# A change to a kernel

A Trainium2 kernel in Tile for eight cores. Each change is traced through the code before it is run; then its result is given, and at the end why.

## The inputs

From the reference program:

~~~python
D_MODEL = 1024
BATCH = 1
SEQ = 2048
DEPTH = 1
CHUNK = 64
QBLOCK = 128
HEAD_DIM = 64
MIX_WIDTH = D_MODEL
A_HEADS = 4
A_WIDTH = A_HEADS * 2 * HEAD_DIM
B_HEADS = 8
B_WIDTH = B_HEADS * HEAD_DIM
IN_WIDTH = 6 * 512
D_FF = ((8 * D_MODEL // 3 + 255) // 256) * 256
PLE_DIM = 256
ROPE_THETA = 10000.0
LN_EPS = 1e-5
DEEPNORM_ALPHA = (2.0 * DEPTH) ** 0.25
DEEPNORM_BETA = (8.0 * DEPTH) ** -0.25
kernel_name = "hymba_diff_stickbreak_deepnorm_encoder"
_first_inputs = setup_float32
_narrow_inputs = setup_float32
~~~

The reference program's inputs, by name, type and shape, before any split over the cores:

~~~text
x: bfloat16 [1, 2048, 1024]
p: bfloat16 [1, 1, 2048, 256]
ln_emb_g: bfloat16 [1024]
ln_emb_b: bfloat16 [1024]
w_in: bfloat16 [1, 1024, 3072]
lam_q1: bfloat16 [1, 64]
lam_k1: bfloat16 [1, 64]
lam_q2: bfloat16 [1, 64]
lam_k2: bfloat16 [1, 64]
subln_g: bfloat16 [1, 128]
w_out: bfloat16 [1, 1024, 1024]
ln1_g: bfloat16 [1, 1024]
ln1_b: bfloat16 [1, 1024]
w_ffn_gate: bfloat16 [1, 1024, 2816]
w_ffn_up: bfloat16 [1, 1024, 2816]
w_ffn_down: bfloat16 [1, 2816, 1024]
ln2_g: bfloat16 [1, 1024]
ln2_b: bfloat16 [1, 1024]
w_ple_gate: bfloat16 [1, 1024, 1024]
b_ple_gate: bfloat16 [1, 1024]
w_ple_proj: bfloat16 [1, 256, 1024]
ln3_g: bfloat16 [1, 1024]
ln3_b: bfloat16 [1, 1024]
~~~

## The kernel

This version passes the check below.

~~~python
import numpy as np
import ml_dtypes
from concourse import mybir
import concourse.bass as bass
BF = mybir.dt.bfloat16
F16 = mybir.dt.float16
F32 = mybir.dt.float32
ACT = mybir.ActivationFunctionType
ALU = mybir.AluOpType
AX = mybir.AxisListType
ENG = mybir.EngineType
ALPHA = 2.0 ** 0.25
EPS = 1e-5
GROUPS = [list(range(8))]
NEG = -1e30
def input_shard_spec():
    return {}
def _consts():
    P = 128
    ident = np.eye(P)
    rot = np.zeros((P, P))
    for d in range(32):
        rot[64 + d + 32, 64 + d] = -1.0
        rot[64 + d, 64 + d + 32] = 1.0
    kk, qq = np.meshgrid(np.arange(P), np.arange(P), indexing="ij")
    strict = np.where(kk >= qq, NEG, 0.0)
    mq = np.zeros((P, P))
    mq[64, 0:64] = NEG
    mk = np.zeros((P, P))
    mk[64, 64:128] = 1.0
    cb = np.concatenate([ident, rot, strict, mq, mk], axis=1).astype(ml_dtypes.bfloat16)
    ntri = np.where(kk >= qq, -1.0, 0.0)
    sel = np.zeros((16, 16))
    for b in range(16):
        sel[b, 0:b] = 1.0
    ch = np.concatenate([ntri, np.broadcast_to(sel.reshape(1, -1), (P, 256))], axis=1).astype(np.float16)
    ksel = np.zeros((64, 2048))
    for b in range(16):
        ksel[b, b * 128:(b + 1) * 128] = -1.0
        ksel[32 + b, b * 128:(b + 1) * 128] = -1.0
    inv = (1.0 / (np.float32(10000.0) ** (np.arange(0, 64, 2, dtype=np.float32) / np.float32(64)))).astype(np.float32)
    ang = np.arange(2048, dtype=np.float32)[:, None] * inv[None, :]
    ang = np.concatenate([ang, ang], axis=-1).T
    cs = np.stack([np.cos(ang), np.sin(ang)], axis=1)
    return cb, ch, ksel.astype(ml_dtypes.bfloat16), cs.astype(ml_dtypes.bfloat16)
def _merge(*gens):
    state = [[g, n, 0] for g, n in gens]
    while state:
        s = min(state, key=lambda s: (s[2] + 0.5) / s[1])
        try:
            next(s[0])
            s[2] += 1
        except StopIteration:
            state.remove(s)
def _run(gen):
    for _ in gen:
        pass
def kernel(tc, ins, outs):
    nc = tc.nc
    with tc.manual_schedule(engines={ENG.PE, ENG.Activation, ENG.DVE, ENG.Pool, ENG.SP}):
        _body(tc, nc, ins, outs[0])
def _body(tc, nc, ins, out):
    cb_np, ch_np, ks_np, cs_np = _consts()
    cb_d = nc.inline_tensor(cb_np, name="cst_b")
    ch_d = nc.inline_tensor(ch_np, name="cst_h")
    ks_d = nc.inline_tensor(ks_np, name="cst_ks")
    cs_d = nc.inline_tensor(cs_np, name="cst_cs")
    with (
        tc.sbuf_pool(name="cp", bufs=1) as cp,
        tc.sbuf_pool(name="sm", bufs=2) as sm,
        tc.sbuf_pool(name="wa", bufs=1, side="right") as wa,
        tc.psum_pool(name="pp", bufs=6) as pp,
        tc.psum_pool(name="pa", bufs=1) as pa,
    ):
        wb_cm = tc.sbuf_pool(name="wb", bufs=1, side="right")
        wb = wb_cm.__enter__()
        wk_cm = tc.sbuf_pool(name="wk", bufs=3, side="right")
        wk = wk_cm.__enter__()
        hp_cm = tc.sbuf_pool(name="hp", bufs=1, side="right")
        hp = hp_cm.__enter__()
        rp_cm = tc.sbuf_pool(name="rp", bufs=2, side="right")
        rp = rp_cm.__enter__()
        hq_cm = tc.sbuf_pool(name="hq", bufs=1)
        hq = hq_cm.__enter__()
        def bank():
            return pp.tile([128, 512], F32, name="s", tag="s")
        def bankb():
            return pp.tile([128, 8, 128], BF, name="sb", tag="s")
        def acc(j):
            return pa.tile([128, 512], F32, name=f"acc{j}")
        def load(t, src):
            nc.sync.dma_start(out=t, in_=src)
        def flat(name):
            return ins[name][0, :] if len(ins[name].shape) == 2 else ins[name][:]
        def bcast(t, name):
            load(t, flat(name).rearrange("(o n) -> o n", o=1).partition_broadcast(128))
            return t
        cb = cp.tile([128, 5, 128], BF, name="cb")
        nc.scalar.dma_start(out=cb[:].rearrange("p a b -> p (a b)"), in_=cb_d[:, :])
        ident, rotm, smask, mqm, mkm = (cb[:, i] for i in range(5))
        PN = (("ln_emb_g", 8), ("ln_emb_b", 8), ("ln1_g", 8), ("ln1_b", 8), ("ln2_g", 8), ("ln2_b", 8), ("subln_g", 1))
        pcb = cp.tile([128, 49], BF, name="pcb")
        pcf = cp.tile([128, 49], F32, name="pcf")
        cols = {}
        o = 0
        for n, w in PN:
            cols[n] = pcf[:, o:o + w]
            if o < 16:
                nc.scalar.dma_start(out=pcb[:, o:o + w], in_=flat(n).rearrange("(k p) -> p k", p=128))
            o += w
        pid = nc.sync.partition_id()
        xs = [hq.tile([128, 1024], BF, name=f"x{t}") for t in range(2)]
        for t in range(2):
            load(xs[t][:], ins["x"][0, bass.ds(pid * 128 + t * 1024, 128), :])
        wi = hp.tile([128, 8, 448], BF, name="wi")
        wv = ins["w_in"][0].rearrange("(k p) n -> p k n", p=128)
        for o, s, w in ((0, pid * 64 + 1536, 64), (64, pid * 64, 64), (128, pid * 64 + 2048, 64), (192, pid * 64 + 512, 64)):
            load(wi[:, :, o:o + w], wv[:, :, bass.ds(s, w)])
        K4 = wa.tile([128, 4, 2048], BF, name="K4")
        KA, KB, QA, QB = (K4[:, i] for i in range(4))
        cs = hq.tile([128, 2, 2048], BF, name="cs")
        ch = wb.tile([128, 384], F16, name="ch")
        ntri = ch[:, 0:128]
        mhalf = cp.tile([128, 4], F32, name="mhalf")
        nc.gpsimd.memset(mhalf[:], -0.5)
        warm = sm.tile([128, 1], F32, name="warm", bufs=1)
        nc.scalar.activation(warm[:], mhalf[:, 0:1], ACT.Softplus)
        dum = hq.tile([128, 512], BF, name="dum")
        nc.vector.memset(dum[:], 0.0)
        def spin(n):
            ps = bank()
            for _ in range(n):
                nc.tensor.matmul(ps[:], lhsT=dum[:, 0:128], rhs=dum[:], start=True, stop=True)
        def ln_stat(y, js, st):
            for j in js:
                nc.vector.bn_stats(out=st[:, j, :], in_=y[:, j * 512:(j + 1) * 512])
        def ln_rs(st):
            mv = sm.tile([128, 2], F32, name="mv")
            nc.vector.bn_aggr(out=mv[:], in_=st[:].rearrange("p a b -> p (a b)"))
            rs = sm.tile([128, 1], F32, name="rs")
            nc.gpsimd.tensor_scalar(out=rs[:], in0=mv[:, 1:2], scalar1=EPS, scalar2=None, op0=ALU.add)
            nc.gpsimd.tensor_tensor(out=rs[:], in0=rs[:], in1=mhalf[:, 0:1], op=ALU.pow)
            return mv, rs
        def ln_apply(y, mv, rs, pool, name):
            xh = pool.tile([128, 1024], BF, name=name)
            for j in range(2):
                sl = slice(j * 512, (j + 1) * 512)
                nc.vector.tensor_scalar(out=xh[:, sl], in0=y[:, sl], scalar1=mv[:, 0:1], scalar2=rs[:], op0=ALU.subtract, op1=ALU.mult)
            return xh
        def new_st():
            return sm.tile([128, 2, 6], F32, name="st")
        def transposed(xh, dsts, g, b):
            for h in range(2):
                ps = bankb()
                for k in range(4):
                    kt = h * 4 + k
                    nc.tensor.transpose(ps[:, k], xh[:, kt * 128:(kt + 1) * 128], ident)
                for k in range(4):
                    kt = h * 4 + k
                    if h == 0:
                        nc.vector.tensor_scalar(out=dsts[h][:, k, :], in0=ps[:, k], scalar1=g[:, kt:kt + 1], scalar2=b[:, kt:kt + 1], op0=ALU.mult, op1=ALU.add)
                    else:
                        nc.scalar.activation(dsts[h][:, k, :], ps[:, k], ACT.Identity, bias=b[:, kt:kt + 1], scale=g[:, kt:kt + 1])
        xhs, has, hos = [], [], []
        for t in range(2):
            hos.append([hq.tile([128, 4, 128], BF, name=f"ho{t}{h}") for h in range(2)])
            has.append([hp.tile([128, 8, 4, 128], BF, name=f"ha{t}{h}") for h in range(2)])
        def view(a):
            return a[:].rearrange("p r k f -> p r (k f)")
        spin(8)
        def after_send(ap):
            nc.gpsimd.memset(ap, 0.0)
        with tc.collective(replica_groups=GROUPS, shared_outs=[view(a) for h in has for a in h], sems=4) as cc:
            for t in range(2):
                st = new_st()
                ln_stat(xs[t], (0, 1), st)
                mv, rs = ln_rs(st)
                xhs.append(ln_apply(xs[t], mv, rs, hq, f"xh{t}"))
                if t == 0:
                    nc.vector.tensor_copy(pcf[:, 0:16], pcb[:, 0:16])
                transposed(xhs[t], hos[t], cols["ln_emb_g"], cols["ln_emb_b"])
                for h in range(2):
                    inc = cc.remote_dma_broadcast_einops(view(has[t][h]), hos[t][h][:].rearrange("p k f -> p (k f)"),
                                                         remote_sem=cc.sems[2 * t + h], repeat="R p f -> S p R f")
                spin(8)
                if t == 0:
                    after_send(cs[64:128, 0, 0:1])
                    after_send(wi[:, 0, 256:257])
            for i in range(4):
                cc.wait_inc(cc.sems[i], inc, acquire=[view(has[i // 2][i % 2])])
        for j in range(2):
            load(cs[64:128, j, 0:1024], cs_d[:, j, 0:1024])
        for o, s, w in ((256, pid * 64 + 2560, 64), (320, (pid // 2) * 128 + 1024, 128)):
            load(wi[:, :, o:o + w], wv[:, :, bass.ds(s, w)])
        after_send(cs[64:128, 0, 1024:1025])
        for j in range(2):
            load(cs[64:128, j, 1024:2048], cs_d[:, j, 1024:2048])
        after_send(KB[64:128, 0:1])
        load(KB[64:128, :], ks_d[:, :])
        load(ch[:], ch_d[:, :])
        o = 0
        for n, w in PN:
            if o >= 16:
                load(pcb[:, o:o + w], flat(n).rearrange("(k p) -> p k", p=128))
            o += w
        bcs = hq.tile([128, 2, 1024], BF, name="bcs")
        bcast(bcs[:, 0], "ln_emb_g")
        bcast(bcs[:, 1], "ln_emb_b")
        bc1 = cp.tile([128, 2, 1024], BF, name="bc1")
        bcast(bc1[:, 0], "ln1_g")
        bcast(bc1[:, 1], "ln1_b")
        lams = sm.tile([128, 4, 64], BF, name="lams", bufs=1)
        for i, n in enumerate(("lam_q1", "lam_k1", "lam_q2", "lam_k2")):
            load(lams[:, i], ins[n][0:1, :].partition_broadcast(128))
        nc.gpsimd.memset(KA[0:64, :], 0.0)
        nc.gpsimd.memset(KA[0:1, :], 1.0)
        c2 = wb.tile([128, 16, 128], BF, name="c2")
        nc.gpsimd.memset(c2[:], 0.0)
        V = wb.tile([128, 16, 193], BF, name="V")
        nc.gpsimd.memset(V[:, :, 192:193], 1.0)
        def resid(r, xh, g, b):
            nc.gpsimd.tensor_tensor(out=r[:], in0=xh[:], in1=g, op=ALU.mult)
            nc.gpsimd.tensor_tensor(out=r[:], in0=r[:], in1=b, op=ALU.add)
            return r
        hres = [cp.tile([128, 1024], BF, name=f"hres{t}") for t in range(2)]
        def qk_mm(ps, c, qk, kts):
            r0 = (c % 2) * 4
            for kt in kts:
                nc.tensor.matmul(ps[:], lhsT=wi[:, kt, qk * 128:qk * 128 + 128], rhs=has[c // 2][kt // 4][:, r0:r0 + 4, kt % 4, :],
                                 start=(kt == 0), stop=(kt == 7))
        def qk_out(ps, c, qk):
            sl = slice(c * 512, (c + 1) * 512)
            tmp = rp.tile([128, 512], BF, name="qkraw", bufs=4)
            nc.scalar.activation(tmp[:], ps[:], ACT.Copy, scale=0.125 if qk == 0 else 1.0)
            nc.gpsimd.tensor_copy((QB, KB)[qk][0:64, sl], tmp[0:64, :])
            t1 = rp.tile([128, 512], BF, name="ropet1")
            nc.vector.tensor_tensor(out=t1[64:128, :], in0=tmp[64:128, :], in1=cs[64:128, 0, sl], op=ALU.mult)
            return tmp, t1
        def qk_rope(tmp, t1, c, qk):
            sl = slice(c * 512, (c + 1) * 512)
            rp_ = bank()
            nc.tensor.matmul(rp_[:], lhsT=rotm, rhs=tmp[:], start=True, stop=True)
            t2 = rp.tile([128, 512], BF, name="ropet2")
            nc.vector.tensor_tensor(out=t2[64:128, :], in0=rp_[64:128, :], in1=cs[64:128, 1, sl], op=ALU.mult)
            nc.vector.tensor_tensor(out=(QA, KA)[qk][64:128, sl], in0=t1[64:128, :], in1=t2[64:128, :], op=ALU.add)
        def qk_second():
            late = []
            for c in (2, 3):
                for qk in range(2):
                    ps = acc(qk)
                    qk_mm(ps, c, qk, range(0, 4))
                    yield
                    qk_mm(ps, c, qk, range(4, 8))
                    late.append((*qk_out(ps, c, qk), c, qk))
                    if len(late) > 1:
                        qk_rope(*late.pop(0))
                    yield
            yield
            while late:
                qk_rope(*late.pop(0))
        def v_block(blk):
            t, r = blk // 8, blk % 8
            ps = acc(blk % 2)
            for kt in range(8):
                nc.tensor.matmul(ps[:, 0:192], lhsT=has[t][kt // 4][:, r, kt % 4, :], rhs=wi[:, kt, 256:448], start=(kt == 0), stop=(kt == 7))
            nc.scalar.activation(V[:, blk, 0:192], ps[:, 0:192], ACT.Copy)
        sps = [(wa if c == 3 else wb).tile([128, 4 * c + 4, 512], F16, name=f"sp{c}") for c in range(4)]
        mp = wb.tile([128, 16, 4], F32, name="mp")
        def pass1(c):
            nb = 4 * c + 4
            mx = [(4 * c + qi, pc) for qi in range(4) for pc in range(c + 1)]
            sp = sps[c]
            for b0 in range(0, nb, 2):
                post = []
                for b in (b0, b0 + 1):
                    i = b - 4 * c
                    off = max(0, i) * 128
                    z = bank()
                    nc.tensor.matmul(z[:, off:512], lhsT=KB[0:64, b * 128:(b + 1) * 128], rhs=QB[0:64, c * 512 + off:(c + 1) * 512], start=True, stop=True)
                    qb, pc = mx[b]
                    n = min(512, (qb + 1) * 128 - pc * 512)
                    s = bank()
                    diag = pc == qb // 4
                    nc.tensor.matmul(s[:, 0:n], lhsT=QA[64:128, qb * 128:(qb + 1) * 128], rhs=KA[64:128, pc * 512:pc * 512 + n], start=True, stop=not diag)
                    if diag:
                        nc.tensor.matmul(s[:, n - 128:n], lhsT=mqm[64:128, :], rhs=mkm[64:128, :], start=False, stop=True)
                    post.append((b, i, off, z, qb, pc, n, s))
                for b, i, off, z, qb, pc, n, s in post:
                    nc.scalar.activation(sp[:, b, off:512], z[:, off:512], ACT.Softplus)
                    if i >= 0:
                        nc.gpsimd.affine_select(out=sp[:, b, off:off + 128], in_=sp[:, b, off:off + 128], pattern=[[1, 128]],
                                                compare_op=ALU.is_gt, fill=0.0, base=0, channel_multiplier=-1)
                    nc.vector.tensor_reduce(out=mp[:, qb, pc:pc + 1], in_=s[:, 0:n], axis=AX.X, op=ALU.max)
                yield
        def carry(c):
            sp = sps[c]
            cps = bank()
            for qi in range(4):
                qb = 4 * c + qi
                b0 = min(1, qb)
                for b in range(b0, qb + 1):
                    nc.tensor.matmul(cps[:, qi * 16:qi * 16 + 16], lhsT=sp[:, b, qi * 128:(qi + 1) * 128],
                                     rhs=ch[:, 128 + b * 16:144 + b * 16], start=(b == b0), stop=(b == qb))
                if qi % 2:
                    yield
            m = sm.tile([128, 4], F32, name="mrow")
            cc_ = slice(4 * c, 4 * c + 4)
            nc.vector.tensor_reduce(out=m[:], in_=mp[:, cc_, 0:c + 1], axis=AX.X, op=ALU.max)
            nc.vector.tensor_scalar(out=c2[:, cc_, 0:1].rearrange("p a o -> p (a o)"), in0=m[:], scalar1=-1.0, scalar2=None, op0=ALU.mult)
            cv = cps[:, 0:64].rearrange("p (a m) -> p a m", m=16)
            nc.vector.tensor_copy(c2[:, cc_, 64:80], cv)
            nc.vector.tensor_tensor(out=c2[:, cc_, 96:112], in0=cv, in1=c2[:, cc_, 64:80], op=ALU.subtract)
            yield
            mt = bankb()
            for qi in range(4):
                nc.tensor.transpose(mt[:, qi], c2[:, 4 * c + qi], ident)
            sl = slice(c * 512, (c + 1) * 512)
            mtf = mt[:, 0:4].rearrange("p a b -> p (a b)")
            nc.vector.tensor_copy(QA[0:64, sl], mtf[0:64, :])
            nc.vector.tensor_copy(QB[64:128, sl], mtf[64:128, :])
            yield
        send = [wb.tile([128, 8, 192], BF, name=f"send{t}") for t in range(2)]
        recvb = [cp.tile([128, 8, 192], BF, name=f"recv{t}") for t in range(2)]
        pend = []
        accs = {}
        def pv():
            c, b, pT, aT = pend.pop(0)
            if b == 0:
                accs[c] = [acc(j) for j in range(2)]
            i = b - 4 * c
            for qi in range(max(0, i), 4):
                a = accs[c][qi // 2]
                o = (qi % 2) * 256
                last = b == 4 * c + qi
                nc.tensor.matmul(a[:, o + 64:o + 193], lhsT=pT[:, qi * 128:(qi + 1) * 128], rhs=V[:, b, 64:193],
                                 start=(b == 0 and qi % 2 == 0), stop=last, skip_group_check=True)
                nc.tensor.matmul(a[:, o:o + 64], lhsT=aT[:, qi * 128:(qi + 1) * 128], rhs=V[:, b, 0:64],
                                 start=False, stop=last, skip_group_check=True)
            for j in range(2):
                if b == 4 * c + 2 * j + 1:
                    t, d = c // 2, (4 * c + 2 * j) % 8
                    a = accs[c][j][:].rearrange("p (q f) -> p q f", q=2)
                    rl = sm.tile([128, 2, 1], F32, name="rl")
                    nc.vector.reciprocal(rl[:], a[:, :, 192:193])
                    nc.vector.tensor_tensor(out=send[t][:, d:d + 2, 64:192], in0=a[:, :, 64:192], in1=rl[:].broadcast_to([128, 2, 128]), op=ALU.mult)
                    nc.vector.tensor_copy(send[t][:, d:d + 2, 0:64], a[:, :, 0:64])
        def pass2(c):
            nb = 4 * c + 4
            sp = sps[c]
            for b in range(nb):
                i = b - 4 * c
                off = max(0, i) * 128
                qs = slice(c * 512 + off, (c + 1) * 512)
                ks = slice(b * 128, (b + 1) * 128)
                S = bank()
                nc.tensor.matmul(S[:, off:512], lhsT=KA[:, ks], rhs=QA[:, qs], start=True, stop=True)
                Es = bank()
                nc.tensor.matmul(Es[:, off:512], lhsT=KB[:, ks], rhs=QB[:, qs], start=True, stop=False)
                nc.tensor.matmul(Es[:, off:512], lhsT=ntri, rhs=sp[:, b, off:512], start=False, stop=(i < 0))
                if i >= 0:
                    nc.tensor.matmul(Es[:, off:off + 128], lhsT=ident, rhs=smask, start=False, stop=True)
                pT = wk.tile([128, 512], BF, name="pT")
                aT = wk.tile([128, 512], BF, name="aT")
                nc.scalar.activation(pT[:, off:512], S[:, off:512], ACT.Exp)
                if i >= 0:
                    nc.vector.memset(pT[64:128, off:off + 64], 0.0)
                nc.scalar.activation(aT[:, off:512], Es[:, off:512], ACT.Exp)
                pend.append((c, b, pT, aT))
                if len(pend) > 1:
                    pv()
                yield
        def exchange(t):
            with tc.collective(replica_groups=GROUPS, shared_outs=[recvb[t][:]], sems=1) as cc:
                (recv,) = cc.sems
                inc = cc.remote_dma_broadcast_einops(recvb[t][:], send[t][:], remote_sem=recv, rearrange="R p S f -> S p R f")
                cc.wait_inc(recv, inc, acquire=[recvb[t][:]])
        pss = [acc(0), acc(1), bank(), bank()]
        for kts in (range(0, 4), range(4, 8)):
            for n in range(4):
                qk_mm(pss[n], n // 2, n % 2, kts)
                if kts[0]:
                    pss[n] = (*qk_out(pss[n], n // 2, n % 2), n // 2, n % 2)
                    if n:
                        qk_rope(*pss[n - 1])
        v_block(0)
        qk_rope(*pss[3])
        for blk in (1, 2, 3):
            v_block(blk)
        gu = {}
        def load_gu(g, view_):
            n = min(512, 2816 - g * 512)
            for j, w in enumerate(("w_ffn_gate", "w_ffn_up")):
                load(view_[:, j, :, 0:n], ins[w][0, :, g * 512:g * 512 + n].rearrange("(k p) n -> p k n", p=128))
            gu[g] = view_
        pools = {}
        def open_pool(name, **kw):
            pools[name] = tc.sbuf_pool(name=name, bufs=1, **kw)
            return pools[name].__enter__()
        def close_pool(name):
            pools.pop(name).__exit__(None, None, None)
        wga = []
        def p1():
            late = []
            for c in range(4):
                for k, _ in enumerate(pass1(c)):
                    yield
                    if k >= 1 and late:
                        try:
                            next(late[0])
                        except StopIteration:
                            late.pop(0)
                if c < 3:
                    late.append(carry(c))
                if c in (1, 2):
                    resid(hres[c - 1], xhs[c - 1], bcs[:, 0], bcs[:, 1])
                if c == 2:
                    hq_cm.__exit__(None, None, None)
                    wga.append(open_pool("wga"))
                    for g in range(3):
                        load_gu(g, wga[0].tile([128, 2, 8, 512], BF, name=f"gu{g}"))
            for g in late:
                _run(g)
        first = p1()
        def some(n):
            for _ in range(n):
                next(first)
                yield
        _merge((qk_second(), 9), (some(6), 6))
        def vs():
            for blk in range(4, 13):
                v_block(blk)
                yield
        _merge((vs(), 9), (first, 14))
        nc.scalar.activation(warm[:], mhalf[:, 0:1], ACT.Exp)
        g3 = carry(3)
        next(g3)
        next(g3)
        v_block(13)
        next(g3)
        lexp = cp.tile([128, 2], F32, name="lexp")
        for i in range(2):
            pr = sm.tile([128, 64], F32, name="lpr")
            nc.vector.tensor_tensor(out=pr[:], in0=lams[:, 2 * i], in1=lams[:, 2 * i + 1], op=ALU.mult)
            nc.vector.tensor_reduce(out=lexp[:, i:i + 1], in_=pr[:], axis=AX.X, op=ALU.add)
        v_block(14)
        _run(g3)
        v_block(15)
        nlam = cp.tile([128, 1], F32, name="nlam")
        nc.scalar.activation(lexp[:], lexp[:], ACT.Exp)
        nc.vector.tensor_scalar(out=nlam[:], in0=lexp[:, 1:2], scalar1=lexp[:, 0:1], scalar2=-0.2, op0=ALU.subtract, op1=ALU.add)
        nc.vector.tensor_copy(pcf[:, 16:49], pcb[:, 16:49])
        sg = cp.tile([128, 1], F32, name="sg")
        nc.vector.tensor_scalar(out=sg[:], in0=cols["subln_g"], scalar1=0.8, scalar2=None, op0=ALU.mult)
        rp_cm.__exit__(None, None, None)
        hp_cm.__exit__(None, None, None)
        wgt = open_pool("wgb")
        tp = open_pool("tp")
        wo = wgt.tile([128, 8, 1024], BF, name="wo")
        for k in range(0, 8, 4):
            load(wo[:, k:k + 4], ins["w_out"][0, k * 128:(k + 4) * 128, :].rearrange("(k p) n -> p k n", p=128))
        load_gu(3, wgt.tile([128, 2, 8, 512], BF, name="gu3"))
        def resid_add(pss_, r):
            y = tp.tile([128, 1024], F32, name="y", bufs=2)
            st = new_st()
            for j in range(2):
                sl = slice(j * 512, (j + 1) * 512)
                nc.vector.scalar_tensor_tensor(out=y[:, sl], in0=r[:, sl], scalar=ALPHA, in1=pss_[j][:], op0=ALU.mult, op1=ALU.add)
                ln_stat(y, (j,), st)
            return (y, *ln_rs(st))
        def combine(t):
            rv = recvb[t][:].rearrange("p (h m) f -> p h m f", m=2)
            d = tp.tile([128, 4, 128], F32, name="d")
            nc.vector.scalar_tensor_tensor(out=d[:], in0=rv[:, :, 1, 64:192], scalar=nlam[:], in1=rv[:, :, 0, 64:192], op0=ALU.mult, op1=ALU.add)
            ma = tp.tile([128, 8, 128], BF, name="ma")
            sq = tp.tile([128, 4, 128], F32, name="sq", tag="y", bufs=2)
            nc.vector.tensor_tensor(out=sq[:], in0=d[:], in1=d[:], op=ALU.mult)
            ss = sm.tile([128, 4], F32, name="ss")
            nc.vector.tensor_reduce(out=ss[:], in_=sq[:], axis=AX.X, op=ALU.add)
            nc.gpsimd.tensor_scalar(out=ss[:], in0=ss[:], scalar1=1.0 / 128, scalar2=EPS, op0=ALU.mult, op1=ALU.add)
            nc.gpsimd.tensor_tensor(out=ss[:], in0=ss[:], in1=mhalf[:], op=ALU.pow)
            nc.vector.tensor_copy(ma[:, 4:8].rearrange("p a (b c) -> p (a b) c", c=64), recvb[t][:, :, 0:64])
            nc.vector.tensor_tensor(out=ma[:, 0:4], in0=d[:], in1=ss[:].rearrange("p (a o) -> p a o", o=1).broadcast_to([128, 4, 128]), op=ALU.mult)
            return ma
        def out_proj(t, ma):
            mT = tp.tile([128, 8, 128], BF, name="mT", tag="hT", bufs=3)
            for h in (1, 0):
                ps = bankb()
                for k in range(4):
                    nc.tensor.transpose(ps[:, k], ma[:, h * 4 + k], ident)
                if h == 0:
                    nc.vector.tensor_scalar(out=mT[:, 0:4], in0=ps[:, 0:4], scalar1=sg[:], scalar2=None, op0=ALU.mult)
                else:
                    nc.scalar.activation(mT[:, 4:8], ps[:, 0:4], ACT.Copy)
            ac = [bank() for j in range(2)]
            for j in range(2):
                for k, kt in enumerate((4, 5, 6, 7, 0, 1, 2, 3)):
                    nc.tensor.matmul(ac[j][:], lhsT=mT[:, kt], rhs=wo[:, kt, j * 512:(j + 1) * 512], start=(k == 0), stop=(k == 7))
            return resid_add(ac, hres[t])
        def new_hT():
            return tp.tile([128, 8, 128], BF, name="hT", bufs=3)
        def to_hT(xh, g, b):
            hT = new_hT()
            transposed(xh, [hT[:, 0:4], hT[:, 4:8]], g, b)
            return hT
        r1 = [cp.tile([128, 1024], BF, name=f"r1{t}") for t in range(2)]
        r2 = [cp.tile([128, 1024], BF, name=f"r2{t}", tag=f"hres{t}") for t in range(2)]
        _run(pass2(3))
        p = pass2(2)
        next(p)
        load_gu(4, wa.tile([128, 2, 8, 512], BF, name="gu4", tag="sp3"))
        _run(p)
        p = pass2(1)
        next(p)
        exchange(1)
        for _ in range(4):
            next(p)
        ma1 = combine(1)
        _run(p)
        pv()
        y1, mv1, rs1 = out_proj(1, ma1)
        x1 = ln_apply(y1, mv1, rs1, sm, "xh_d")
        _run(pass2(0))
        pv()
        exchange(0)
        h1 = to_hT(x1, cols["ln1_g"], cols["ln1_b"])
        wk_cm.__exit__(None, None, None)
        wb_cm.__exit__(None, None, None)
        nc.scalar.activation(warm[:], mhalf[:, 0:1], ACT.Silu)
        dn = open_pool("dn", side="right")
        bpl = dn.tile([128, 1024], BF, name="bpl")
        one0 = dn.tile([128, 128], BF, name="one0")
        ptok = dn.tile([128, 2, 256], BF, name="ptok")
        pw = dn.tile([128, 2, 1024], BF, name="pw")
        wdA = wa.tile([128, 8, 1024], BF, name="wdA", tag="K4")
        wdB = dn.tile([128, 10, 1024], BF, name="wdB")
        gu5 = dn.tile([128, 2, 8, 256], BF, name="gu5")
        def wdn(f):
            return wdA[:, f] if f < 8 else wdB[:, f - 8] if f < 18 else wdC[:, f - 18]
        def gate_up(hT, gT, gs):
            for g in gs:
                nt = min(4, 22 - g * 4)
                gp, up = bank(), bank()
                for dst, j in ((gp, 0), (up, 1)):
                    for f in range(nt):
                        for kt in range(8):
                            nc.tensor.matmul(dst[:, f * 128:(f + 1) * 128], lhsT=gu[g][:, j, kt, f * 128:(f + 1) * 128], rhs=hT[:, kt],
                                             start=(kt == 0), stop=(kt == 7))
                sl = dn.tile([128, 512], BF, name="silu", bufs=2)
                nc.scalar.activation(sl[:, 0:nt * 128], gp[:, 0:nt * 128], ACT.Silu)
                nc.vector.tensor_tensor(out=gT[:, g * 4:g * 4 + nt].rearrange("p a b -> p (a b)"), in0=sl[:, 0:nt * 128], in1=up[:, 0:nt * 128], op=ALU.mult)
        def new_gT():
            return dn.tile([128, 22, 128], BF, name="gT")
        def down(gT, r):
            ac = [acc(j) for j in range(2)]
            for j in range(2):
                for f in range(22):
                    nc.tensor.matmul(ac[j][:], lhsT=gT[:, f], rhs=wdn(f)[:, j * 512:(j + 1) * 512], start=(f == 0), stop=(f == 21))
            return resid_add(ac, r)
        gT1 = new_gT()
        gate_up(h1, gT1, (0,))
        resid(r1[1], x1, bc1[:, 0], bc1[:, 1])
        ma0 = combine(0)
        def load_dn(view_, k0, n, gate=True):
            if gate:
                nc.gpsimd.tensor_copy(view_[:, 0, 0:1], recvb[0][:, 0, 0:1])
            load(view_, ins["w_ffn_down"][0, k0 * 128:(k0 + n) * 128, :].rearrange("(k p) n -> p k n", p=128))
        for j in range(2):
            nc.gpsimd.tensor_copy(gu5[:, j, 0, 0:1], recvb[0][:, 0, 0:1])
        load_gu(5, gu5)
        for k in (0, 4):
            load_dn(wdA[:, k:k + 4], k, 4)
        for k in (0, 5):
            load_dn(wdB[:, k:k + 5], 8 + k, 5)
        gate_up(h1, gT1, (1, 2))
        y0, mv0, rs0 = out_proj(0, ma0)
        wo2 = wgt.tile([128, 8192], BF, name="wo2", tag="wo")
        wdC = wo2[:, 0:4096].rearrange("p (k n) -> p k n", n=1024)
        load_dn(wdC, 18, 4, gate=False)
        bc23 = wo2[:, 4096:8192].rearrange("p (a n) -> p a n", a=4)
        for i, n in enumerate(("ln2_g", "ln2_b", "ln3_g", "ln3_b")):
            bcast(bc23[:, i], n)
        x0 = ln_apply(y0, mv0, rs0, sm, "xh_d")
        gate_up(h1, gT1, (3,))
        h0 = to_hT(x0, cols["ln1_g"], cols["ln1_b"])
        gate_up(h1, gT1, (4, 5))
        resid(r1[0], x0, bc1[:, 0], bc1[:, 1])
        nc.gpsimd.memset(bpl[:], 0.0)
        load(bpl[0:1, :], ins["b_ple_gate"][0:1, :])
        nc.gpsimd.memset(one0[:], 0.0)
        nc.gpsimd.memset(one0[0:1, :], 1.0)
        for t in range(2):
            load(ptok[:, t], ins["p"][0, 0, bass.ds(pid * 128 + t * 1024, 128), :])
        load(pw[:], ins["w_ple_proj"][0].rearrange("(k p) n -> p k n", p=128))
        nc.gpsimd.tensor_scalar(out=pw[:], in0=pw[:], scalar1=0.5, scalar2=None, op0=ALU.mult)
        y1, mv1, rs1 = down(gT1, r1[1])
        gT0 = new_gT()
        gate_up(h0, gT0, (0,))
        x1 = ln_apply(y1, mv1, rs1, sm, "xh_d")
        gate_up(h0, gT0, (1,))
        plg = wga[0].tile([128, 8, 1024], BF, name="plg", tag="gu0")
        load(plg[:], ins["w_ple_gate"][0].rearrange("(k p) n -> p k n", p=128))
        h1 = to_hT(x1, cols["ln2_g"], cols["ln2_b"])
        resid(r2[1], x1, bc23[:, 0], bc23[:, 1])
        pps = bankb()
        pT = sm.tile([128, 4, 128], BF, name="pTt", bufs=1)
        for k in range(4):
            nc.tensor.transpose(pps[:, k], ptok[:, k // 2, (k % 2) * 128:(k % 2) * 128 + 128], ident)
        nc.scalar.activation(pT[:], pps[:, 0:4], ACT.Copy)
        gate_up(h0, gT0, (2, 3, 4, 5))
        def ple_mm(t, hT, banks):
            for j in range(2):
                js = slice(j * 512, (j + 1) * 512)
                gp, ep = banks[2 * j](), banks[2 * j + 1]()
                for k in range(2):
                    nc.tensor.matmul(ep[:], lhsT=pT[:, t * 2 + k], rhs=pw[:, k, js], start=(k == 0), stop=(k == 1))
                nc.tensor.matmul(gp[:], lhsT=one0[:], rhs=bpl[:, js], start=True, stop=False)
                for kt in range(8):
                    nc.tensor.matmul(gp[:], lhsT=hT[:, kt], rhs=plg[:, kt, js], start=False, stop=(kt == 7))
                yield gp, ep
        def ple_y(gps, r):
            y = tp.tile([128, 1024], F32, name="y", bufs=2)
            st = new_st()
            for j in range(2):
                js = slice(j * 512, (j + 1) * 512)
                gp, ep = gps[j]
                th = dn.tile([128, 512], BF, name="th", bufs=2)
                nc.scalar.activation(th[:], gp[:], ACT.Tanh, scale=0.5)
                ge_ = tp.tile([128, 512], F32, name="gate_e", tag="d")
                nc.vector.scalar_tensor_tensor(out=ge_[:], in0=th[:], scalar=1.0, in1=ep[:], op0=ALU.add, op1=ALU.mult)
                nc.vector.scalar_tensor_tensor(out=y[:, js], in0=r[:, js], scalar=ALPHA, in1=ge_[:], op0=ALU.mult, op1=ALU.add)
                ln_stat(y, (j,), st)
            return (y, *ln_rs(st))
        def gather(t, o, ev, halves, make):
            with tc.collective(replica_groups=GROUPS, shared_outs=[ev[:, 0], ev[:, 1]], sems=2) as cc:
                for j in range(2):
                    js = slice(j * 512, (j + 1) * 512)
                    make(j, js)
                    inc = cc.remote_dma_broadcast_einops(ev[:, j], o[:, js], remote_sem=cc.sems[j], repeat="R p f -> S p R f")
                for j in range(2):
                    cc.wait_inc(cc.sems[j], inc, acquire=[ev[:, j]])
            for j in range(2):
                load(out[0, t * 1024:(t + 1) * 1024, j * 512:(j + 1) * 512].rearrange("(r p) d -> p r d", p=128), ev[:, j])
        def finish(t, y, mv, rs):
            o = tp.tile([128, 1024], BF, name="o", tag="ma")
            ev = wga[0].tile([128, 2, 8, 512], BF, name=f"ev{t}", tag=f"gu{1 + t}")
            if t:
                nmr = sm.tile([128, 1], F32, name="nmr")
                nc.vector.scalar_tensor_tensor(out=nmr[:], in0=mv[:, 0:1], scalar=-1.0, in1=rs[:], op0=ALU.mult, op1=ALU.mult)
                def make(j, js):
                    xo = sm.tile([128, 512], BF, name="xo")
                    nc.scalar.activation(xo[:], y[:, js], ACT.Identity, bias=nmr[:], scale=rs[:])
                    nc.vector.tensor_tensor(out=xo[:], in0=xo[:], in1=bc23[:, 2, js], op=ALU.mult)
                    nc.vector.tensor_tensor(out=o[:, js], in0=xo[:], in1=bc23[:, 3, js], op=ALU.add)
            else:
                for j in range(2):
                    js = slice(j * 512, (j + 1) * 512)
                    nc.vector.scalar_tensor_tensor(out=y[:, js], in0=y[:, js], scalar=mv[:, 0:1], in1=bc23[:, 2, js], op0=ALU.subtract, op1=ALU.mult)
                def make(j, js):
                    nc.vector.scalar_tensor_tensor(out=o[:, js], in0=y[:, js], scalar=rs[:], in1=bc23[:, 3, js], op0=ALU.mult, op1=ALU.add)
            gather(t, o, ev, 2, make)
        y0, mv0, rs0 = down(gT0, r1[0])
        x0 = ln_apply(y0, mv0, rs0, sm, "xh_d")
        gps1 = list(ple_mm(1, h1, [bank] * 4))
        h0 = to_hT(x0, cols["ln2_g"], cols["ln2_b"])
        resid(r2[0], x0, bc23[:, 0], bc23[:, 1])
        yl, mvl, rsl = ple_y(gps1, r2[1])
        gps0 = list(ple_mm(0, h0, [lambda: acc(0), lambda: acc(1), bank, bank]))
        finish(1, yl, mvl, rsl)
        yl, mvl, rsl = ple_y(gps0, r2[0])
        finish(0, yl, mvl, rsl)
        close_pool("dn")
        close_pool("tp")
        close_pool("wgb")
        close_pool("wga")
~~~

## The check

Each version is built for the chip and then run in the instruction-level simulator with its race detector on. The run must end, and the outputs must be finite and agree with the reference within bounds. A version can fail by a data race, a semaphore race, a deadlock, NaN or inf, wrong values, a read of memory that it has not written, or a refusal by the build. The simulator fills memory that was never written with NaN and refuses most reads of bytes that still belong to an earlier tile. Tile gives a tile its slot at its first write; tiles of one tag take their slots in the order in which the code first writes them, while other ready work may be reordered; a deadlock over slots is found when the kernel is built. The race detector takes semaphore waits and drains, with what follows from them, as order. Queue order serves between TensorE's matmuls and transposes, except in the row-tile case below; on another engine it does not order a compute instruction's write after an earlier compute instruction's read, whatever the distance. It also counts as data races, when nothing orders them, two engines on one PSUM bank and 32-partition quadrant, reads included; two matmuls from different row tiles of one tiling mode into one bank and quadrant; and two Pool instructions in which different Q7 cores both read or both write the same 16 partitions, the cores being counted from each operand's start partition. A wait on an engine's compute instruction covers its earlier compute instructions. Most reads of SBUF or PSUM bytes last written under another tensor's name are refused, padding included.

## Change 1, to the kernel above

~~~diff
--- before.py
+++ after.py
@@ -2,6 +2,7 @@
 import ml_dtypes
 from concourse import mybir
 import concourse.bass as bass
+from concourse.libnrt import PhysicalAddress, get_dma_mask_from_physical, logical_to_physical_core_id
 BF = mybir.dt.bfloat16
 F16 = mybir.dt.float16
 F32 = mybir.dt.float32
@@ -630,19 +631,20 @@
                 nc.vector.scalar_tensor_tensor(out=y[:, js], in0=r[:, js], scalar=ALPHA, in1=ge_[:], op0=ALU.mult, op1=ALU.add)
                 ln_stat(y, (j,), st)
             return (y, *ln_rs(st))
-        def gather(t, o, ev, halves, make):
-            with tc.collective(replica_groups=GROUPS, shared_outs=[ev[:, 0], ev[:, 1]], sems=2) as cc:
-                for j in range(2):
-                    js = slice(j * 512, (j + 1) * 512)
-                    make(j, js)
-                    inc = cc.remote_dma_broadcast_einops(ev[:, j], o[:, js], remote_sem=cc.sems[j], repeat="R p f -> S p R f")
-                for j in range(2):
-                    cc.wait_inc(cc.sems[j], inc, acquire=[ev[:, j]])
-            for j in range(2):
-                load(out[0, t * 1024:(t + 1) * 1024, j * 512:(j + 1) * 512].rearrange("(r p) d -> p r d", p=128), ev[:, j])
-        def finish(t, y, mv, rs):
+        evs = [wga[0].tile([128, 2, 8, 512], BF, name=f"ev{t}", tag=f"gu{1 + t}") for t in range(2)]
+        def to_first(cc, sem, dst, src):
+            for arm in tc.SwitchCoreId([ENG.Pool]):
+                rank = arm.logical % 8
+                base = arm.logical - rank
+                phys = [logical_to_physical_core_id(base + r, arm.node_id_4, trn_type="TRN2") for r in range(8)]
+                masks = [get_dma_mask_from_physical(p_, phys[0]) for p_ in phys]
+                pa_ = PhysicalAddress.from_phys(phys[0], node_id=arm.node_id_4)
+                cc.remote_dma(dst[:, rank], src, remote_sem=sem, pid=pa_.pnc, routing_id=pa_.rid, dma_engine_mask=masks[rank])
+                if rank == 0:
+                    cc.wait_inc(sem, sum(bin(m_).count("1") for m_ in masks), acquire=[dst])
+        def finish(cc, t, y, mv, rs):
             o = tp.tile([128, 1024], BF, name="o", tag="ma")
-            ev = wga[0].tile([128, 2, 8, 512], BF, name=f"ev{t}", tag=f"gu{1 + t}")
+            ev = evs[t]
             if t:
                 nmr = sm.tile([128, 1], F32, name="nmr")
                 nc.vector.scalar_tensor_tensor(out=nmr[:], in0=mv[:, 0:1], scalar=-1.0, in1=rs[:], op0=ALU.mult, op1=ALU.mult)
@@ -657,17 +659,22 @@
                     nc.vector.scalar_tensor_tensor(out=y[:, js], in0=y[:, js], scalar=mv[:, 0:1], in1=bc23[:, 2, js], op0=ALU.subtract, op1=ALU.mult)
                 def make(j, js):
                     nc.vector.scalar_tensor_tensor(out=o[:, js], in0=y[:, js], scalar=rs[:], in1=bc23[:, 3, js], op0=ALU.mult, op1=ALU.add)
-            gather(t, o, ev, 2, make)
+            for j in range(2):
+                js = slice(j * 512, (j + 1) * 512)
+                make(j, js)
+                to_first(cc, cc.sems[2 * t + j], ev[:, j], o[:, js])
+                load(out[0, t * 1024:(t + 1) * 1024, js].rearrange("(r p) d -> p r d", p=128), ev[:, j])
         y0, mv0, rs0 = down(gT0, r1[0])
         x0 = ln_apply(y0, mv0, rs0, sm, "xh_d")
         gps1 = list(ple_mm(1, h1, [bank] * 4))
         h0 = to_hT(x0, cols["ln2_g"], cols["ln2_b"])
         resid(r2[0], x0, bc23[:, 0], bc23[:, 1])
-        yl, mvl, rsl = ple_y(gps1, r2[1])
-        gps0 = list(ple_mm(0, h0, [lambda: acc(0), lambda: acc(1), bank, bank]))
-        finish(1, yl, mvl, rsl)
-        yl, mvl, rsl = ple_y(gps0, r2[0])
-        finish(0, yl, mvl, rsl)
+        with tc.collective(replica_groups=GROUPS, shared_outs=[e[:, j] for e in evs for j in range(2)], sems=4) as cc:
+            yl, mvl, rsl = ple_y(gps1, r2[1])
+            gps0 = list(ple_mm(0, h0, [lambda: acc(0), lambda: acc(1), bank, bank]))
+            finish(cc, 1, yl, mvl, rsl)
+            yl, mvl, rsl = ple_y(gps0, r2[0])
+            finish(cc, 0, yl, mvl, rsl)
         close_pool("dn")
         close_pool("tp")
         close_pool("wgb")
~~~

### Trace

1. The hunks, in order.
   - Import: three host-side address helpers, used at trace time only.
   - `gather` removed: one two-semaphore collective per `t`, a broadcast from every core to every core, two waits on every core, then two loads to `out`.
   - `evs` added: `ev0` and `ev1`, pool `wga`, tags `gu1` and `gu2`, now made before `finish`.
   - `to_first` added: Pool-only core switch, one `remote_dma` per core into `dst[:, rank]`, with a wait in the arm of rank 0.
   - `finish` takes `cc` and uses `evs[t]`; its loop does make, `to_first` and the store for each `j`.
   - Tail: one collective with four semaphores around both `ple_y`, the `ple_mm(0, ...)` and both `finish` calls.

2. Shapes. `ev[:, j]` is `[128, 8, 512]`, so `dst[:, rank]` is `[128, 512]`, and `o[:, js]` is `[128, 512]`. All are bf16 in SBUF. Rank 0 writes row group 0, rank 3 group 3 and rank 7 group 7, so the eight writers are disjoint. The store rearranges 1024 rows to `p r d` with r = 8, which equals the shape of `ev[:, j]`. Global row `t*1024 + r*128 + p` agrees with the input slice `pid * 128 + t * 1024`. Shapes close.

3. Slots. `ev0` takes `gu1` and `ev1` takes `gu2`, each one slot of 2·8·512·2 = 16384 bytes per partition, the same as before. Are the old contents finished? Their last readers are the matmuls of `gate_up(h0, gT0, (2, 3, 4, 5))` for group 2 and `gate_up(h0, gT0, (1,))` for group 1. Both stand before `down(gT0, ...)` and hence before the new collective. `plg` uses `gu0`, a different slot. No overlap with live weights.

4. Semaphores. Indices are `2 * t + j`: finish(1) uses 2 then 3, finish(0) uses 0 then 1. Each is waited on once. The target on rank 0 is the sum of the eight mask popcounts; rank r's send uses `masks[rank]`, built from its own physical id towards `phys[0]`. The page on DMA in the Trainium skill says each participating engine posts +1 when its own data lands. If the helper's mask names the engines that post, the count is exactly met only when all eight sends land. With one wait per semaphore, no second round of increments can satisfy it early. How `remote_dma` counts is in lines not printed; nothing printed contradicts the sum.

5. Can rank 0's wait close a cycle? On rank 0 the Pool order is send t=1 j=0, wait, send j=1, wait, and the same for t=0. Each other core sends four times with no printed wait between, and no core needs data from rank 0 to make its own. From its peers, rank 0's wait for semaphore 2 needs only the first send of each of ranks 1 to 7. `make` for t=1 is on ACT and DVE, for t=0 on DVE. The `ple_y` and `ple_mm` instructions put no Pool work on other cores behind rank 0, except `ln_rs`, which is local. No cycle appears in the printed lines.

6. Reuse of `o`. Tag `ma` in `tp` has one slot, so finish(0)'s `o` replaces finish(1)'s. Before, the collective of finish(1) closed with a wait on every core; now ranks 1 to 7 have no such wait. Does the DVE write of the second `o` race with the outgoing read? Tile releases a tile after all its accessors, and the `remote_dma` in an arm is one. Whether that release rests on local completion of a remote send inside a switch arm is not printed. It is left as a possible but unproved race. Between j=0 and j=1 the halves of `o` are disjoint column ranges.

7. Arithmetic of the tail. For t=1, `nmr`, `xo` and the two vector operations are unchanged. For t=0, `y[:, js]` is rewritten before either `make`, as before. `yl` of t=1 and then t=0 use the two `y` slots. The banks of `gps0` are `acc(0)`, `acc(1)` and two from `bank`; the order of `ple_y`, `ple_mm` and `finish` is kept. Values on rank 0 therefore match the old ones.

8. Who writes `ev` before the store reads it? On rank 0, eight remote writes and its wait with `acquire=[dst]`. The store is `load(out[0, ...], ev[:, j])`, outside `to_first` and outside any arm, so it is issued on SP by every core. Follow rank 3: its arm runs `cc.remote_dma(dst[:, rank], src, ..., pid=pa_.pnc, routing_id=pa_.rid, ...)` with the address built from `phys[0]`. The bytes land in rank 0's SBUF. `if rank == 0:` is false, so no wait is traced in that arm.

9. Does anything else write rank 3's `ev1[:, 0]`? All eight arms target `phys[0]`. The old `repeat="R p f -> S p R f"` broadcast, which filled every core's copy, is gone, and no local instruction writes `evs`. Listing `e[:, j]` in `shared_outs` names the buffers open to peers; no printed line puts data there.

10. What lies in those bytes on rank 3? Slot `gu2` was last written by the weight load `load_gu(g, ...)` under the name `gu2`; slot `gu1` likewise. The store for t=1, j=0 then reads `ev1[:, 0]`, 8·512·2 = 8192 bytes per partition that were written under the other name. The check refuses most reads of bytes last written under another tensor's name. The same holds for ranks 1 to 7 and all four stores.

11. Could only rank 0's result be compared? The name `to_first` suggests that intention. It would protect the comparison of values on rank 0, but the read on the other seven cores still happens, because the store is not in the arm. If the collective's opening counts as a claim of `shared_outs` for the new name, the read would pass the name test and yield weight values in those cores' `out`. Whether those copies are compared is not printed.

12. Weighing. Shapes, slots, semaphore counts and the wait order close. The certain finding is the unguarded store on ranks 1 to 7, whose `ev` receives no write and still holds `gu1` and `gu2` bytes; it is met at the first store of finish(1) on those cores. The release of `o` ranks second, as merely possible. A pass would require that untouched shared buffers count as written and that only rank 0's output is compared. The forecast is a refused read of another tile's data.

Verdict before the run: it reads memory that it has not written, or goes out of bounds (chance of passing: 30 in 100).

### Result

The version read memory that it had not written, or went out of bounds.

~~~text
concourse.bass_interp.WorkerFailure: Worker process crashed during simulation: 2 (exit code 1), 4 (exit code 1), 5 (exit code 1), 7 (exit code 1), 8 (exit code 1)
Worker 2 raised RuntimeError: Attempt to read data for sbuf tensor ev1_2873 (id: 234) accessed memory that's potentially conflicting with
- gu2_764 (line 421, id: 78)
(The other workers' errors are in this exception's `raised`, and on stderr.)
~~~

## Trying a fix

Step 10 found it, resting on steps 8 and 9. Worker 2's `ev1_2873` (id 234) is the unfilled `ev1`, and `gu2_764` (line 421, id 78) is the weight tile last written in slot `gu2`. The store must run only in rank 0's arm, for all four halves.

~~~diff
--- before.py
+++ after.py
@@ -633,5 +633,5 @@
             return (y, *ln_rs(st))
         evs = [wga[0].tile([128, 2, 8, 512], BF, name=f"ev{t}", tag=f"gu{1 + t}") for t in range(2)]
-        def to_first(cc, sem, dst, src):
+        def to_first(cc, sem, dst, src, res):
             for arm in tc.SwitchCoreId([ENG.Pool]):
                 rank = arm.logical % 8
@@ -643,4 +643,5 @@
                 if rank == 0:
                     cc.wait_inc(sem, sum(bin(m_).count("1") for m_ in masks), acquire=[dst])
+                    nc.gpsimd.dma_start(out=res, in_=dst)
         def finish(cc, t, y, mv, rs):
             o = tp.tile([128, 1024], BF, name="o", tag="ma")
@@ -663,6 +664,6 @@
                 js = slice(j * 512, (j + 1) * 512)
                 make(j, js)
-                to_first(cc, cc.sems[2 * t + j], ev[:, j], o[:, js])
-                load(out[0, t * 1024:(t + 1) * 1024, js].rearrange("(r p) d -> p r d", p=128), ev[:, j])
+                to_first(cc, cc.sems[2 * t + j], ev[:, j], o[:, js],
+                         out[0, t * 1024:(t + 1) * 1024, js].rearrange("(r p) d -> p r d", p=128))
         y0, mv0, rs0 = down(gT0, r1[0])
         x0 = ln_apply(y0, mv0, rs0, sm, "xh_d")
~~~

Ranks 1 to 7 no longer read `evs`, and in rank 0's arm the store waits for that arm's announced count. It is issued on Pool, the only engine in the switch. Pool on rank 0 may now hold for its peers, but they send without needing its data. Open risks are a plain DMA present in one arm only, the mask sum as a count, and a comparison of the other cores' unwritten `out`. Chance of passing: 60 in 100.

The patched version passed the check.

The pass confirms that the store inside rank 0's arm meets no refusal, and that the seven other cores' unwritten `out` is accepted; the patched version was not run on a chip. It cures the fault: ranks 1 to 7 no longer read `ev`. It gives up their stores and SP as the issuing engine, so rank 0's Pool now waits for each half's count before later Pool work.

## Why change 1 failed

The rule is in the stated check: most reads of bytes last written under another tensor's name are refused. It applies core by core, so data landing in rank 0's buffer makes no other core's buffer readable.

Before the change the `repeat="R p f -> S p R f"` broadcast filled every core's `ev`, and the wait with `acquire=[ev[:, j]]` put each core's store after that data.

On a chip the read itself does not fault: by the code, those cores would store stale weight bytes into their `out`, while rank 0's store reads received data. Whether a wrong `out` on the seven cores counts as harm is not settled by the printed code. Not run on a chip.

The trace in hindsight. The forecast was right. Steps 8 to 10 decided it.

Step 5 is false in "On rank 0 the Pool order is send t=1 j=0, wait, send j=1, wait": by default `cc.wait_inc` executes nothing and holds no engine; later accesses to the `acquire` buffer wait. Its finding of no cycle stands. Step 6 makes the same mistake in "closed with a wait on every core": the old waits held later accesses to `ev`, not the reuse of `o`.

Step 11's doubt whether `shared_outs` claims the bytes is settled: it did not. Its other doubt is settled by the patched version, which stores nothing on ranks 1 to 7 and passed, so their copies need not match.

Step 4 rested on the unprinted counting of `remote_dma`, step 6 on unprinted release rules; the doubt about `o` applies equally to the patched version, which passed.

To carry over. When a broadcast to all cores is narrowed to one receiver, check each read of the receive buffer that still runs on the other cores, and who last wrote those bytes there, especially when the buffer shares a pool tag with earlier tiles.
